# A change to a kernel

A Trainium2 kernel in Tile. Each change is traced through the code before it is run; then its result is given, and at the end why.

## The inputs

From the reference program:

~~~python
D_MODEL = 1024
BATCH = 1
SEQ = 512
DEPTH = 2
CTX_LEN = 256
GRID_W = 64
HEAD_DIM = 64
A_Q_HEADS = 6
A_KV_HEADS = 2
F_GROUPS = 4
F_GROUP_CH = 64
C_Q_HEADS = 6
C_KV_HEADS = 2
WINDOW = 128
Q_BLOCK = 128
ROPE_THETA = 10000.0
AXIS_ROT = HEAD_DIM // 2
D_FF = -(-8 * D_MODEL // (3 * 256)) * 256
NORM_EPS = 1e-6
NEG_INF = -1e30
Q_A_W = A_Q_HEADS * HEAD_DIM
KV_A_W = A_KV_HEADS * HEAD_DIM
F_W = F_GROUPS * F_GROUP_CH
Q_C_W = C_Q_HEADS * HEAD_DIM
KV_C_W = C_KV_HEADS * HEAD_DIM
IN_WIDTH = Q_A_W + 2 * KV_A_W + F_W + Q_C_W + 2 * KV_C_W
MIX_WIDTH = Q_A_W + F_W + Q_C_W
kernel_name = 'hybrid_dit_global_fourier_window_heads'
_drawn_inputs = setup_inputs
def setup_inputs(seed: int = 0) -> dict:
    key = jax.random.key(seed)
    ks = jax.random.split(key, 18)
    n = jax.random.normal
    f32 = jnp.float32
    return {
        'x': n(ks[0], (BATCH, SEQ, D_MODEL), f32),
        'c': n(ks[1], (BATCH, D_MODEL), f32),
        'ctx': n(ks[2], (BATCH, CTX_LEN, D_MODEL), f32),
        'c_ctx': n(ks[3], (D_MODEL,), f32),
        'w_ada': 0.02 * n(ks[4], (DEPTH, D_MODEL, 6 * D_MODEL), f32),
        'b_ada': 0.01 * n(ks[5], (DEPTH, 6 * D_MODEL), f32),
        'g_mix': 1.0 + 0.05 * n(ks[6], (DEPTH, D_MODEL), f32),
        'g_ffn': 1.0 + 0.05 * n(ks[7], (DEPTH, D_MODEL), f32),
        'w_in': n(ks[8], (DEPTH, D_MODEL, IN_WIDTH), f32) * D_MODEL ** -0.5,
        'q_norm': 1.0 + 0.05 * n(ks[9], (DEPTH, HEAD_DIM), f32),
        'k_norm': 1.0 + 0.05 * n(ks[10], (DEPTH, HEAD_DIM), f32),
        'sink': 0.5 * n(ks[11], (DEPTH, C_Q_HEADS), f32),
        'w_out': n(ks[12], (DEPTH, MIX_WIDTH, D_MODEL), f32) * MIX_WIDTH ** -0.5,
        'w_gate': n(ks[13], (DEPTH, D_MODEL, D_FF), f32) * D_MODEL ** -0.5,
        'w_up': n(ks[14], (DEPTH, D_MODEL, D_FF), f32) * D_MODEL ** -0.5,
        'w_down': n(ks[15], (DEPTH, D_FF, D_MODEL), f32) * D_FF ** -0.5,
        'g_final': 1.0 + 0.05 * n(ks[16], (D_MODEL,), f32),
    }
def setup_inputs(seed=0):
    import zlib
    import numpy as np
    out = dict(_drawn_inputs(seed))
    spreads = {}
    factors = {'b_ada': 3.653, 'g_mix': 4.863, 'q_norm': 8.0, 'k_norm': 8.0, 'sink': 8.0}
    for name, (base, spread) in spreads.items():
        noise = np.random.default_rng([zlib.crc32(name.encode()), seed]).standard_normal(out[name].shape)
        drawn = base * np.exp(spread * noise) if base else spread * noise
        out[name] = __import__('jax').numpy.asarray(drawn.astype(out[name].dtype))
    for name, factor in factors.items():
        out[name] = (out[name] * factor).astype(out[name].dtype)
    return out
~~~

## The kernel

This version passes the check below. Parts that the changes do not touch are left out, as marked.

~~~python
import math
from contextlib import ExitStack
import concourse.bass as bass
import concourse.tile as tile
from concourse import mybir
from concourse.masks import make_identity
from concourse._compat import with_exitstack
F32 = mybir.dt.float32
F32R = mybir.dt.float32r
BF16 = mybir.dt.bfloat16
AF = mybir.ActivationFunctionType
ALU = mybir.AluOpType
# ... lines 13 to 15 left out
P = 128
D = 1024
KB = D // P
SX = 512
SC = 256
T = SX + SC
TBX = SX // P
TBC = SC // P
TB = T // P
HD = 64
DFF = 2816
FB = DFF // P
DEPTH = 2
EPS = 1e-6
NEG = -1e30
XR = (0, SX)
CR = (SX, T)
C_COS, C_SIN, C_MLO, C_MHI, C_BDC, C_BDS = 0, 256, 512, 640, 768, 896
NCST = 1024
class Builder:
# ... lines 36 to 40 left out
        self.sm = pool(name="sm", bufs=4)
        self.wp = pool(name="wp", bufs=2)
# ... lines 43 to 46 left out
    def nm(self, s):
        self.n += 1
        return f"{s}_{self.n}"
    def const(self, shape, name, dt=F32):
        return self.cp.tile(shape, dt, name=name, tag=name)
    def lg(self):
        return self.lgp.tile([P, 2, 512], F32, name=self.nm("lg"), tag="lg")
    def mm(self):
        return self.mmp.tile([P, 512], F32, name=self.nm("mm"), tag="mm")
    def small(self, w, tag):
        return self.sm.tile([P, w], F32, name=self.nm(tag), tag=tag)
    def mm3(self, out, pairs):
        n = len(pairs)
        for i, (lh, ll, rh, rl) in enumerate(pairs):
            self.nc.tensor.matmul(out, lh, rh, start=(i == 0), stop=False)
            self.nc.tensor.matmul(out, lh, rl, start=False, stop=False)
            self.nc.tensor.matmul(out, ll, rh, start=False, stop=(i == n - 1))
    def split(self, hi, lo, src):
# ... lines 65 to 73 stand in the diff
        hs = []
        krow = src.rearrange("(k p) w -> p k w", p=P)
        step = min(nk, (2048 // w) // per * per)
        for k0 in range(0, nk, step):
            kn = min(step, nk - k0)
            r = self.raw()
            rv = r[:, 0 : kn * w].rearrange("p (k w) -> p k w", w=w)
            self.nc.sync.dma_start(rv, krow[:, k0 : k0 + kn, :])
            for s in range(0, kn, per):
                h, l = self.whl()
                n = min(per, kn - s)
                self.split(h[:, 0 : n * w], l[:, 0 : n * w], r[:, s * w : (s + n) * w])
                for j in range(n):
                    hs.append((h[:, j * w : (j + 1) * w], l[:, j * w : (j + 1) * w]))
        return hs
    def load_pair(self, src):
        r = self.raw()
        rv = r.rearrange("p (k w) -> p k w", w=256)
        self.nc.sync.dma_start(rv, src.rearrange("(k p) w -> p k w", p=P))
        return rv
    def pair_half(self, rv, j):
        h, l = self.whl()
        hv = h.rearrange("p (k w) -> p k w", w=P)
        lv = l.rearrange("p (k w) -> p k w", w=P)
        self.split(hv, lv, rv[:, :, j * P : (j + 1) * P])
        return hv, lv
    def setup(self):
        nc, a = self.nc, self.a
        self.ident = self.const([P, P], "ident")
        make_identity(nc, self.ident)
        self.identb = self.const([P, P], "identb", BF16)
# ... lines 105 to 113 left out
        self.mlo = self.const([P, P], "mlo", BF16)
        self.mhi = self.const([P, P], "mhi", BF16)
        self.bd = []
        with self.tc.tile_pool(name="su", bufs=1, reuse_waits="tile") as sp:
# ... lines 118 to 147 left out
        self.bada = [vt1[:, 48 * l : 48 * (l + 1)] for l in range(DEPTH)]
        self.gmix = [vt1[:, 96 + 8 * l : 104 + 8 * l] for l in range(DEPTH)]
        self.gffn = [vt1[:, 112 + 8 * l : 120 + 8 * l] for l in range(DEPTH)]
        self.ada = [self.const([P, 48, 2], f"ada{l}") for l in range(DEPTH)]
        self.smod = [[self.const([P, 8, 2], f"smod{l}{i}") for i in range(2)] for l in range(DEPTH)]
        self.xsc = self.dp.tile([P, KB, T], F32, name="xsc", tag="xsc")
    def layer_consts(self, l):
# ... lines 155 to 164 left out
        for i in range(2):
# ... lines 166 to 168 left out
            nc.gpsimd.tensor_tensor(c, self.cos, gb.to_broadcast([P, TBX, HD]), op=ALU.mult)
            nc.gpsimd.tensor_tensor(
                s[:, :, 0:32], self.sin[:, :, 0:32], gb[:, :, 32:64].to_broadcast([P, TBX, 32]), op=ALU.mult
            )
            nc.gpsimd.tensor_tensor(
                s[:, :, 32:64], self.sin[:, :, 32:64], gb[:, :, 0:32].to_broadcast([P, TBX, 32]), op=ALU.mult
# ... lines 175 to 209 stand in the diff
        self.nc.vector.scalar_tensor_tensor(
            self.smod[l][i], sc, 1.0, g.unsqueeze(2).to_broadcast([P, 8, 2]), op0=ALU.add, op1=ALU.mult
        )
    def sh(self, l, i, k, s):
        return self.ada[l][:, 24 * i + k, s : s + 1]
    def gt(self, l, i, k, s):
        return self.ada[l][:, 24 * i + 16 + k, s : s + 1]
    def sc(self, l, i, k, s):
        return self.smod[l][i][:, k, s : s + 1]
    def act(self):
        hi = [self.ap.tile([P, T], F32R, name=self.nm("ahi"), tag=f"ahi{k}") for k in range(KB)]
        lo = [self.ap.tile([P, T], F32R, name=self.nm("alo"), tag=f"alo{k}") for k in range(KB)]
        return hi, lo
    def rstd(self, ss, w, scale):
        ms = self.small(8, "ms")
        self.nc.vector.tensor_scalar(ms[:, 0:w], ss, scale, EPS, op0=ALU.mult, op1=ALU.add)
        r = self.small(8, "rs")
        self.nc.gpsimd.tensor_tensor(r[:, 0:w], ms[:, 0:w], self.mhalf[:, 0:w], op=ALU.pow)
# ... lines 228 to 270 stand in the diff
        if first:
            nc.scalar.square(acc[:, r0:r1], src[:, r0:r1])
            return
        sq = self.fp.tile([P, SX], F32, name=self.nm("sq"), tag="sq", bufs=2)
        nc.scalar.square(sq[:, 0 : r1 - r0], src[:, r0:r1])
        nc.vector.tensor_add(acc[:, r0:r1], acc[:, r0:r1], sq[:, 0 : r1 - r0])
    def stat_bc(self, acc, rng):
        nc = self.nc
        r0, r1 = rng
        n = (r1 - r0) // P
        ps = self.mm()
        for t in range(n):
# ... lines 283 to 289 stand in the diff
            self.ident.unsqueeze(1).to_broadcast([P, n, P]),
            r[:, 0:n].unsqueeze(2).to_broadcast([P, n, P]),
            op=ALU.mult,
        )
        bc = self.mm()
# ... lines 295 to 298 left out
    def norm_h(self, hi, lo, xt, bc, rng, l, i, s):
        nc = self.nc
        r0, r1 = rng
        w = r1 - r0
        for k in range(KB):
            shf = self.sh(l, i, k, s)
            hf = self.fp.tile([P, SX], F32, name=self.nm("hf"), tag="hf", bufs=2)
            nc.vector.scalar_tensor_tensor(
                hf[:, 0:w], xt[k][:, r0:r1], self.sc(l, i, k, s), bc, op0=ALU.mult, op1=ALU.mult
            )
            nc.scalar.activation(hi[k][:, r0:r1], hf[:, 0:w], AF.Identity, bias=shf)
# ... lines 310 to 319 stand in the diff
        for kd in "ac":
# ... lines 321 to 369 stand in the diff
        for kv in range(2):
            src = ps[64 * kv : 64 * kv + 64, 0:w]
            for half in range(2):
                nc.scalar.copy(K1[64 * half : 64 * half + 64, kv, r], src)
            nc.vector.tensor_sub(
                K2[64 * kv : 64 * kv + 64, r], src, K1[64 * kv : 64 * kv + 64, kv, r]
            )
# ... lines 377 to 390 stand in the diff
            ps.rearrange("p (h d) -> p h d", d=HD),
            r[:, 0:nh].unsqueeze(2).to_broadcast([P, nh, HD]),
            op=ALU.mult,
        )
# ... lines 395 to 416 stand in the diff
            else:
                nc.gpsimd.tensor_tensor(
                    out, y, self.g[:, i].unsqueeze(1).to_broadcast([P, nh, HD]), op=ALU.mult
# ... lines 420 to 426 stand in the diff
            else:
                nc.scalar.copy(out, src)
        if kind in ("ka", "kc"):
            V = self.V[kind[1]]
# ... lines 431 to 444 stand in the diff
        n = r1 - r0
# ... lines 446 to 470 stand in the diff
        n = (r1 - r0) // P
        t0 = r0 // P
        c0 = (0 if kd == "a" else 384) + pair * P
        ps = self.mm()
        for t in range(n):
            nc.tensor.transpose(ps[:, t * P : (t + 1) * P], self.Q[:, t0 + t, c0 : c0 + P], self.ident)
        out = []
        for j in range(2):
            h = 2 * pair + j
            kv = h // 3
# ... lines 481 to 595 stand in the diff
        full = l < DEPTH - 1
        w = self.a["w_out"][l]
        xt = [self.fp.tile([P, T], F32, name=self.nm("xt"), tag=f"x{k}", bufs=1) for k in range(KB)]
        e = T if full else SX
        for d in range(KB):
            nc.sync.dma_start(xt[d][:, 0:e], self.xsc[:, d, 0:e])
        acc = self.fp.tile([P, T], F32, name=self.nm("acc"), tag="acc", bufs=1)
        bcs = {}
        def one(d, wt, rng, s):
            r0, r1 = rng
            ps = self.mm()[:, 0 : r1 - r0]
            wh, wl = wt
# ... lines 608 to 613 left out
        for dp in range(KB // 2):
            rv = self.load_pair(w[:, dp * 256 : (dp + 1) * 256])
            for j in range(2):
# ... lines 617 to 619 left out
                if full:
                    if d < KB - 3:
                        one(d, wt, CR, 1)
                    else:
                        late.append((d, wt))
# ... lines 625 to 655 stand in the diff
                for k in range(KB):
                    for j in range(2):
                        for i in range(2):
                            o, (wh, wl) = lgs[j][:, i], ws[j][i]
# ... lines 660 to 683 stand in the diff
                    ps = self.mm()[:, 0 : r1 - r0]
                    ds = slice(d * P, (d + 1) * P)
                    self.mm3(
                        ps,
                        [
# ... lines 689 to 691 left out
                    )
                    nc.vector.scalar_tensor_tensor(
                        xt[d][:, r0:r1], ps, self.gt(l, 1, d, s), xt[d][:, r0:r1], op0=ALU.mult, op1=ALU.add
                    )
                    if p == npc - 1:
# ... lines 697 to 714 stand in the diff
                y = self.fp.tile([P, T], F32, name=self.nm("yf"), tag="u", bufs=8)
                nc.vector.scalar_tensor_tensor(
                    y[:, 0:SX], xt[d][:, 0:SX], self.gfin[:, d : d + 1], bc, op0=ALU.mult, op1=ALU.mult
                )
                ys.append(y)
            for tb in range(TBX):
                ps = self.mm()
                for j in range(4):
                    nc.tensor.transpose(ps[:, j * P : (j + 1) * P], ys[j][:, tb * P : (tb + 1) * P], self.ident)
# ... lines 724 to 755 stand in the diff
]
_OUTS = [((1, 512, 1024), "float32")]
_CONSTS = ["cst", "dcx", "dsx", "dcc", "dsc"]
@with_exitstack
def hybrid_dit_kernel(ctx: ExitStack, tc: tile.TileContext, *args):
    Builder(tc, ctx, dict(zip(_INS + _CONSTS + ["out"], args))).build()
def _constants():
# ... lines 763 to 765 left out
    rows = SX // 64
    row = np.repeat(np.arange(rows, dtype=f32), 64)
    col = np.tile(np.arange(64, dtype=f32), rows)
# ... lines 769 to 774 left out
    mlo = np.where(i[None, :] >= i[:, None], 0.0, NEG)
    mhi = np.where(i[None, :] <= i[:, None], 0.0, NEG)
    def dft(n):
# ... lines 778 to 788 left out
def kernel(**inputs):
# ... lines 790 to 797 left out
    for name, a in given.items():
        a = _np.ascontiguousarray(a)
        arrays[f"in_{name}_dram"] = a
        args.append(nc.dram_tensor(f"in_{name}_dram", a.shape, _mybir.dt.from_np(a.dtype), kind="ExternalInput").ap())
    for i, (shape, dtype) in enumerate(_OUTS):
        dt = _mybir.dt.from_np(_np.dtype(dtype))
        args.append(nc.dram_tensor(f"out_{i}_dram", shape, dt, kind="ExternalOutput").ap())
# ... lines 805 to 809 left out
~~~

## The check

Each version is built for the chip and then run in the instruction-level simulator with its race detector on. The run must end, and the outputs must be finite and agree with the reference within bounds. A version can fail by a data race, a semaphore race, a deadlock, NaN or inf, wrong values, a read of memory that it has not written, or a refusal by the build. The simulator fills memory that was never written with NaN and refuses most reads of bytes that still belong to an earlier tile. Tile gives a tile its slot at its first write; tiles of one tag take their slots in the order in which the code first writes them, while other ready work may be reordered; a deadlock over slots is found when the kernel is built. The race detector takes semaphore waits and drains, with what follows from them, as order. Queue order serves between TensorE's matmuls and transposes, except in the row-tile case below; on another engine it does not order a compute instruction's write after an earlier compute instruction's read, whatever the distance. It also counts as data races, when nothing orders them, two engines on one PSUM bank and 32-partition quadrant, reads included; two matmuls from different row tiles of one tiling mode into one bank and quadrant; and two Pool instructions in which different Q7 cores both read or both write the same 16 partitions, the cores being counted from each operand's start partition. A wait on an engine's compute instruction covers its earlier compute instructions. Most reads of SBUF or PSUM bytes last written under another tensor's name are refused, padding included.

## Change 1, to the kernel above

~~~diff
--- before.py
+++ after.py
@@ -65,9 +65,9 @@
         self.nc.scalar.copy(hi, src)
         self.nc.vector.tensor_sub(lo, src, hi)
     def whl(self, w=1024):
-        h = self.wp.tile([P, 1024], F32R, name=self.nm("wh"), tag="wh", bufs=6)
-        l = self.wp.tile([P, 1024], F32R, name=self.nm("wl"), tag="wl", bufs=6)
-        return h, l
+        return self.slot(F32R), self.slot(F32R)
+    def slot(self, dt):
+        return self.wp.tile([P, 1024], dt, name=self.nm("w"), tag="w", bufs=12)
     def raw(self):
         return self.wp.tile([P, 2048], F32, name=self.nm("raw"), tag="raw", bufs=2)
     def load_cols(self, src, nk, w, per):
@@ -175,35 +175,39 @@
             )
             self.gc.append(c)
             self.gs.append(s)
-    def adaln(self, l, g):
-        nc = self.nc
-        ps = self.mm()
+    def adaln(self, l, g, raw=None):
+        nc = self.nc
         w = self.a["w_ada"][l]
-        for k in range(KB):
-            r = self.raw()
+        st = {}
+        def step(k):
+            if k == 0:
+                st["ps"] = self.mm()
+            r = (raw or self.raw)()
             nc.sync.dma_start(r, w[k * P : (k + 1) * P, g * 2048 : (g + 1) * 2048])
             for j in range(4):
                 nc.tensor.matmul(
-                    ps[32 * j : 32 * j + 32, :],
+                    st["ps"][32 * j : 32 * j + 32, :],
                     self.ct[:, k, :],
                     r[:, j * 512 : (j + 1) * 512],
                     start=(k == 0),
                     stop=(k == KB - 1),
                     tile_position=(0, 32 * j),
                 )
-        sb = self.sm.tile([P, 512], F32, name=self.nm("asb"), tag="asb", bufs=1)
-        nc.scalar.copy(sb, ps)
-        pt = self.mm()
-        for cb in range(4):
-            nc.tensor.transpose(pt[:, cb * P : (cb + 1) * P], sb[:, cb * P : (cb + 1) * P], self.ident)
-        dst = self.ada[l][:, 16 * g : 16 * (g + 1), :].rearrange("p (j c) s -> p j c s", c=4)
-        src = pt.rearrange("p (c j s) -> p j c s", c=4, s=32)[:, :, :, 0:2]
-        b = self.bada[l][:, 16 * g : 16 * (g + 1)].rearrange("p (j c) -> p j c", c=4)
-        nc.vector.tensor_tensor(dst, src, b.unsqueeze(3).to_broadcast([P, 4, 4, 2]), op=ALU.add)
-        if g == 0:
-            self.mod(l, 0)
-        if g == 2:
-            self.mod(l, 1)
+        def last():
+            sb = self.sm.tile([P, 512], F32, name=self.nm("asb"), tag="asb", bufs=1)
+            nc.scalar.copy(sb, st["ps"])
+            pt = self.mm()
+            for cb in range(4):
+                nc.tensor.transpose(pt[:, cb * P : (cb + 1) * P], sb[:, cb * P : (cb + 1) * P], self.ident)
+            dst = self.ada[l][:, 16 * g : 16 * (g + 1), :].rearrange("p (j c) s -> p j c s", c=4)
+            src = pt.rearrange("p (c j s) -> p j c s", c=4, s=32)[:, :, :, 0:2]
+            b = self.bada[l][:, 16 * g : 16 * (g + 1)].rearrange("p (j c) -> p j c", c=4)
+            nc.vector.tensor_tensor(dst, src, b.unsqueeze(3).to_broadcast([P, 4, 4, 2]), op=ALU.add)
+            if g == 0:
+                self.mod(l, 0)
+            if g == 2:
+                self.mod(l, 1)
+        return [lambda k=k: step(k) for k in range(KB)] + [last]
     def mod(self, l, i):
         g = (self.gmix if i == 0 else self.gffn)[l]
         sc = self.ada[l][:, 24 * i + 8 : 24 * i + 16, :]
@@ -228,43 +232,45 @@
         return r
     def first_norm(self):
         nc, a = self.nc, self.a
-        xnt = [self.ip.tile([P, T], F32, name=self.nm("xnt"), tag=f"xnt{k}") for k in range(KB)]
+        ip = self.fp = self.ip
+        xt = [ip.tile([P, T], F32, name=self.nm("xt"), tag=f"xt{k}") for k in range(KB)]
         hi, lo = self.act()
-        for s, (src, (r0, r1), ntb) in enumerate(((a["x"][0], XR, TBX), (a["ctx"][0], CR, TBC))):
-            xs, xns = [], []
-            for tb in range(ntb):
-                xt = self.ip.tile([P, D], F32, name=self.nm("xin"), tag="xin", bufs=4)
-                nc.sync.dma_start(xt, src[tb * P : (tb + 1) * P, :])
-                sq = self.ip.tile([P, D], F32, name=self.nm("isq"), tag="isq", bufs=1)
-                ss = self.small(1, "iss")
-                nc.scalar.activation(sq, xt, AF.Square, accum_out=ss)
-                r = self.rstd(ss, 1, 1.0 / D)
-                xn = self.ip.tile([P, D], F32, name=self.nm("xn"), tag="xn", bufs=4)
-                nc.vector.tensor_scalar(xn, xt, r[:, 0:1], None, op0=ALU.mult)
-                xs.append(xt)
-                xns.append(xn)
-            w = r1 - r0
+        raw = lambda: ip.tile([P, 2048], F32, name=self.nm("ra"), tag="ra", bufs=3)
+        steps = self.adaln(0, 0, raw)
+        def load(src, rng, first):
+            r0, r1 = rng
+            n = (r1 - r0) // P
+            ms = self.small(8, "ims")
+            xs = []
+            for t in range(n):
+                xi = ip.tile([P, D], F32, name=self.nm("xin"), tag="xin", bufs=4)
+                nc.sync.dma_start(xi, src[t * P : (t + 1) * P, :])
+                sq = ip.tile([P, D], F32, name=self.nm("isq"), tag="isq", bufs=1)
+                nc.scalar.activation(sq, xi, AF.Square, accum_out=ms[:, t : t + 1])
+                xs.append(xi)
+            for f in first:
+                f()
             for k in range(KB):
                 ps = self.mm()
-                for tb in range(ntb):
-                    nc.tensor.transpose(ps[:, tb * P : (tb + 1) * P], xs[tb][:, k * P : (k + 1) * P], self.ident)
-                xe = self.ip.tile([P, SX], F32, name=self.nm("xe"), tag="xe", bufs=3)
-                nc.scalar.copy(xe[:, 0:w], ps[:, 0:w])
-                nc.scalar.dma_start(self.xsc[:, k, r0:r1], xe[:, 0:w])
-                ps = self.mm()
-                for tb in range(ntb):
-                    nc.tensor.transpose(ps[:, tb * P : (tb + 1) * P], xns[tb][:, k * P : (k + 1) * P], self.ident)
-                nc.vector.tensor_copy(xnt[k][:, r0:r1], ps[:, 0:w])
-        self.adaln(0, 0)
-        for s, (r0, r1) in enumerate((XR, CR)):
-            w = r1 - r0
-            for k in range(KB):
-                scl, shf = self.sc(0, 0, k, s), self.sh(0, 0, k, s)
-                nc.scalar.activation(hi[k][:, r0:r1], xnt[k][:, r0:r1], AF.Identity, bias=shf, scale=scl)
-                hf = self.ip.tile([P, SX], F32, name=self.nm("hf"), tag="hf", bufs=2)
-                nc.vector.tensor_scalar(hf[:, 0:w], xnt[k][:, r0:r1], scl, shf, op0=ALU.mult, op1=ALU.add)
-                nc.vector.tensor_sub(lo[k][:, r0:r1], hf[:, 0:w], hi[k][:, r0:r1])
-        return hi, lo
+                for t in range(n):
+                    nc.tensor.transpose(ps[:, t * P : (t + 1) * P], xs[t][:, k * P : (k + 1) * P], self.ident)
+                if k % 2:
+                    nc.scalar.copy(xt[k][:, r0:r1], ps[:, 0 : r1 - r0])
+                else:
+                    nc.vector.tensor_copy(xt[k][:, r0:r1], ps[:, 0 : r1 - r0])
+                nc.sync.dma_start(self.xsc[:, k, r0:r1], xt[k][:, r0:r1])
+            return self.bc(ms[:, 0:n], n)
+        bx = load(a["x"][0], XR, steps[0:3])
+        for f in steps[3:6]:
+            f()
+        ws = self.qkv_weights(0, 0)
+        for f in steps[6:]:
+            f()
+        self.norm_h(hi, lo, xt, bx, XR, 0, 0, 0)
+        outs = self.qkv_first(hi, lo, ws)
+        bc = load(a["ctx"][0], CR, ())
+        self.norm_h(hi, lo, xt, bc, CR, 0, 0, 1)
+        return hi, lo, ws, outs
     def stat_add(self, acc, src, rng, first):
         nc = self.nc
         r0, r1 = rng
@@ -283,7 +289,10 @@
             nc.tensor.matmul(
                 ps[:, t : t + 1], acc[:, r0 + t * P : r0 + (t + 1) * P], self.ones[:, 0:1], start=True, stop=True
             )
-        r = self.rstd(ps[:, 0:n], n, 1.0 / D)
+        return self.bc(ps[:, 0:n], n)
+    def bc(self, ss, n):
+        nc = self.nc
+        r = self.rstd(ss, n, 1.0 / D)
         dg = self.fp.tile([P, 4, P], F32, name=self.nm("dg"), tag="dg", bufs=1)
         nc.vector.tensor_tensor(
             dg[:, 0:n],
@@ -310,10 +319,32 @@
             nc.vector.scalar_tensor_tensor(
                 lo[k][:, r0:r1], hf[:, 0:w], shf, hi[k][:, r0:r1], op0=ALU.add, op1=ALU.subtract
             )
-    def qkv(self, l, hi, lo):
+    CHUNKS = (
+        ("qa", 0, 384, 2),
+        ("ka", 384, 256, 4),
+        ("kc", 1280, 256, 4),
+        ("qc", 896, 384, 2),
+        ("fb", 640, 256, 4),
+    )
+    def qkv_weights(self, l, ci):
+        kind, c0, w, per = self.CHUNKS[ci]
+        return self.load_cols(self.a["w_in"][l][:, c0 : c0 + w], KB, w, per)
+    def t2(self, shape, name, dt=F32):
+        return self.at.tile(shape, dt, name=self.nm(name), tag="s2", bufs=12)
+    def qkv_first(self, hi, lo, ws):
+        nc = self.nc
+        lgs = [self.lg(), self.lg()]
+        outs = [lgs[t // 2][:, t % 2, 0 : self.CHUNKS[0][2]] for t in range(TBX)]
+        for k in range(KB):
+            for t in range(TBX):
+                ts = slice(t * P, (t + 1) * P)
+                nc.tensor.matmul(outs[t], hi[k][:, ts], ws[k][0], start=(k == 0), stop=False)
+                nc.tensor.matmul(outs[t], hi[k][:, ts], ws[k][1], start=False, stop=False)
+                nc.tensor.matmul(outs[t], lo[k][:, ts], ws[k][0], start=False, stop=(k == KB - 1))
+        return outs
+    def qkv(self, l, hi, lo, ws, outs):
         nc = self.nc
         at = self.at
-        w_in = self.a["w_in"][l]
         full = l < DEPTH - 1
         self.Q = at.tile([P, TB, 768], F32, name=self.nm("Q"), tag="Q", bufs=1)
         self.K1, self.K2, self.V = {}, {}, {}
@@ -321,49 +352,36 @@
             self.K1[kd] = at.tile([P, 2, T], F32R, name=self.nm("K1"), tag="K1" + kd, bufs=1)
             self.K2[kd] = at.tile([P, T], F32R, name=self.nm("K2"), tag="K2" + kd, bufs=1)
             self.V[kd] = at.tile([P, TB, 2, P], F32R, name=self.nm("V"), tag="V" + kd, bufs=1)
-        self.fbt = {}
-        chunks = (
-            ("qa", 0, 384, 2, full),
-            ("ka", 384, 256, 4, True),
-            ("kc", 1280, 256, 4, True),
-            ("qc", 896, 384, 2, full),
-            ("fb", 640, 256, 4, full),
-        )
-        for ci, (kind, c0, w, per, with_ctx) in enumerate(chunks):
-            ws = self.load_cols(w_in[:, c0 : c0 + w], KB, w, per)
-            kr = None
+        self.fb = at.tile([P, TB, 256], F32, name=self.nm("fb"), tag="fb", bufs=1)
+        for ci, (kind, c0, w, per) in enumerate(self.CHUNKS):
+            with_ctx = full or kind in ("ka", "kc")
+            if ci > 0:
+                ws = self.qkv_weights(l, ci)
+            krs = None
             if kind in ("ka", "kc"):
-                kr = at.tile([P, TB, P], F32, name=self.nm("kr"), tag="t3", bufs=5)
+                kx, kc = self.t2([P, TBX, P], "kr"), self.t2([P, TBC, P], "kr")
+                krs = [kx[:, t] for t in range(TBX)] + [kc[:, t] for t in range(TBC)]
             def pairs(tb):
                 ts = slice(tb * P, (tb + 1) * P)
                 return [(hi[k][:, ts], lo[k][:, ts], ws[k][0], ws[k][1]) for k in range(KB)]
             tbs = list(range(TBX)) + (list(range(TBX, TB)) if with_ctx else [])
             if ci == 0:
-                lgs = [self.lg(), self.lg()]
-                outs = [lgs[t // 2][:, t % 2, 0:w] for t in range(TBX)]
-                prs = [pairs(t) for t in range(TBX)]
-                for k in range(KB):
-                    for t in range(TBX):
-                        lh, ll, rh, rl = prs[t][k]
-                        nc.tensor.matmul(outs[t], lh, rh, start=(k == 0), stop=False)
-                        nc.tensor.matmul(outs[t], lh, rl, start=False, stop=False)
-                        nc.tensor.matmul(outs[t], ll, rh, start=False, stop=(k == KB - 1))
                 for t in range(TBX):
-                    self.epilogue(kind, t, outs[t], kr)
+                    self.epilogue(kind, t, outs[t], krs)
                 tbs = tbs[TBX:]
             for tb in tbs:
                 ps = self.mm()[:, 0:w]
                 self.mm3(ps, pairs(tb))
-                self.epilogue(kind, tb, ps, kr)
-            if kr is not None:
+                self.epilogue(kind, tb, ps, krs)
+            if krs is not None:
                 kd = kind[1]
-                self.k_transpose(kd, kr, 0, TBX)
-                self.k_transpose(kd, kr, TBX, TBC)
-    def k_transpose(self, kd, kr, t0, n):
+                self.k_transpose(kd, krs, 0, TBX)
+                self.k_transpose(kd, krs, TBX, TBC)
+    def k_transpose(self, kd, krs, t0, n):
         nc = self.nc
         ps = self.mm()
         for t in range(n):
-            nc.tensor.transpose(ps[:, t * P : (t + 1) * P], kr[:, t0 + t, :], self.ident)
+            nc.tensor.transpose(ps[:, t * P : (t + 1) * P], krs[t0 + t], self.ident)
         r = slice(t0 * P, (t0 + n) * P)
         K1, K2 = self.K1[kd], self.K2[kd]
         w = n * P
@@ -377,14 +395,14 @@
     def head_norm(self, ps, nh):
         nc = self.nc
         w = nh * HD
-        sq = self.at.tile([P, T], F32, name=self.nm("hsq"), tag="t3", bufs=5)
+        sq = self.t2([P, 384], "hsq")
         nc.scalar.square(sq[:, 0:w], ps)
         ss = self.small(8, "hss")
         nc.vector.tensor_reduce(
             ss[:, 0:nh], sq[:, 0:w].rearrange("p (h d) -> p h d", d=HD), axis=AX.X, op=ALU.add
         )
         r = self.rstd(ss[:, 0:nh], nh, 1.0 / HD)
-        y = self.at.tile([P, T], F32, name=self.nm("y"), tag="t3", bufs=5)
+        y = self.t2([P, 384], "y")
         yv = y[:, 0:w].rearrange("p (h d) -> p h d", d=HD)
         nc.vector.tensor_tensor(
             yv,
@@ -395,22 +413,21 @@
         return yv
     def rope(self, out, y, nh, C, S, eng2, eng3):
         nc = self.nc
-        t = self.at.tile([P, T], F32, name=self.nm("rt"), tag="t3", bufs=5)
         w = nh * HD
-        t1 = t[:, 0:w].rearrange("p (h d) -> p h d", d=HD)
-        t2 = t[:, w : 2 * w].rearrange("p (h d) -> p h d", d=HD)
+        t1 = self.t2([P, 384], "t1")[:, 0:w].rearrange("p (h d) -> p h d", d=HD)
+        t2 = self.t2([P, 384], "t2")[:, 0:w].rearrange("p (h d) -> p h d", d=HD)
         bc = lambda v, n: v.unsqueeze(1).to_broadcast([P, nh, n])
         nc.vector.tensor_tensor(t1, y, bc(C, HD), op=ALU.mult)
         eng2.tensor_tensor(t2[:, :, 0:32], y[:, :, 32:64], bc(S[:, 0:32], 32), op=ALU.mult)
         eng2.tensor_tensor(t2[:, :, 32:64], y[:, :, 0:32], bc(S[:, 32:64], 32), op=ALU.mult)
         eng3.tensor_tensor(out, t1, t2, op=ALU.add)
-    def epilogue(self, kind, tb, ps, kr):
+    def epilogue(self, kind, tb, ps, krs):
         nc = self.nc
         isx = tb < TBX
         hv = lambda v: v.rearrange("p (h d) -> p h d", d=HD)
         if kind in ("qa", "ka"):
             i, nh = (0, 6) if kind == "qa" else (1, 2)
-            out = hv(self.Q[:, tb, 0:384] if kind == "qa" else kr[:, tb, :])
+            out = hv(self.Q[:, tb, 0:384] if kind == "qa" else krs[tb])
             y = self.head_norm(ps[:, 0 : nh * HD], nh)
             if isx:
                 self.rope(out, y, nh, self.gc[i][:, tb], self.gs[i][:, tb], nc.gpsimd, nc.vector)
@@ -420,7 +437,7 @@
                 )
         elif kind in ("qc", "kc"):
             nh = 6 if kind == "qc" else 2
-            out = hv(self.Q[:, tb, 384:768] if kind == "qc" else kr[:, tb, :])
+            out = hv(self.Q[:, tb, 384:768] if kind == "qc" else krs[tb])
             src = hv(ps[:, 0 : nh * HD])
             if isx:
                 self.rope(out, src, nh, self.cos[:, tb], self.sin[:, tb], nc.vector, nc.gpsimd)
@@ -431,14 +448,7 @@
             src = hv(ps[:, 128:256])
             self.split(V[:, tb, :, 0:HD], V[:, tb, :, HD:P], src)
         if kind == "fb":
-            h, l = self.fb_tile(tb)
-            self.split(h, l, ps)
-    def fb_tile(self, tb):
-        if tb // 2 not in self.fbt:
-            self.fbt[tb // 2] = tuple(
-                self.at.tile([P, 512], F32R, name=self.nm("fb"), tag="s2", bufs=7) for _ in range(2)
-            )
-        return tuple(t[:, (tb % 2) * 256 : (tb % 2) * 256 + 256] for t in self.fbt[tb // 2])
+            nc.scalar.copy(self.fb[:, tb, :], ps)
     def fourier(self, dft, rng, oh, ol):
         nc = self.nc
         r0, r1 = rng
@@ -446,25 +456,32 @@
         nb = n // P
         t0 = r0 // P
         ys = {}
-        for i in range(2):
-            ws = self.load_cols(dft[i], nb, n, 2)
-            for cb in range(2):
+        st = {}
+        def step(i, cb):
+            if not st:
+                st["h"], st["l"] = self.whl()
+                w = nb * 256
+                self.split(
+                    st["h"][:, 0:w], st["l"][:, 0:w], self.fb[:, t0 : t0 + nb, :].rearrange("p t c -> p (t c)")
+                )
+            if cb == 0:
+                st["w"] = self.load_cols(dft[i], nb, n, 2)
+            ws = st["w"]
+            ps = self.mm()[:, 0:n]
+            prs = []
+            for b in range(nb):
+                cs = slice(b * 256 + cb * P, b * 256 + (cb + 1) * P)
+                prs.append((st["h"][:, cs], st["l"][:, cs], ws[b][0], ws[b][1]))
+            self.mm3(ps, prs)
+            y = self.slot(F32R)
+            yh, yl = y[:, 0:n], y[:, n : 2 * n]
+            self.split(yh, yl, ps)
+            ys[i, cb] = (yh, yl)
+            if i == 1:
                 ps = self.mm()[:, 0:n]
-                prs = []
-                for b in range(nb):
-                    h, l = self.fb_tile(t0 + b)
-                    cs = slice(cb * P, (cb + 1) * P)
-                    prs.append((h[:, cs], l[:, cs], ws[b][0], ws[b][1]))
-                self.mm3(ps, prs)
-                yh = self.at.tile([P, T], F32R, name=self.nm("yh"), tag="t3", bufs=5)[:, 0:n]
-                yl = self.at.tile([P, T], F32R, name=self.nm("yl"), tag="t3", bufs=5)[:, 0:n]
-                self.split(yh, yl, ps)
-                ys[i, cb] = (yh, yl)
-            if i == 1:
-                for cb in range(2):
-                    ps = self.mm()[:, 0:n]
-                    self.mm3(ps, [(*self.bd[j], *ys[j, cb]) for j in range(2)])
-                    self.split(oh[3 + cb][:, r0:r1], ol[3 + cb][:, r0:r1], ps)
+                self.mm3(ps, [(*self.bd[j], *ys[j, cb]) for j in range(2)])
+                self.split(oh[3 + cb][:, r0:r1], ol[3 + cb][:, r0:r1], ps)
+        return [lambda i=i, cb=cb: step(i, cb) for i in range(2) for cb in range(2)]
     def q_pair(self, kd, pair, rng):
         nc = self.nc
         r0, r1 = rng
@@ -481,115 +498,136 @@
             hr = slice(64 * kv, 64 * kv + 64)
             lr = slice(64 - 64 * kv, 128 - 64 * kv)
             src = ps[64 * j : 64 * j + 64, 0 : n * P]
-            qt = self.at.tile([P, 512], F32R, name=self.nm("qt"), tag="s2", bufs=7)
+            qt = self.t2([P, 512], "qt", F32R)
             nc.scalar.activation(qt[hr, 0 : n * P], src, AF.Copy, scale=HD**-0.5)
             nc.vector.scalar_tensor_tensor(
                 qt[lr, 0 : n * P], src, HD**-0.5, qt[hr, 0 : n * P], op0=ALU.mult, op1=ALU.subtract
             )
             out.append(qt)
         return out
-    def head(self, kd, h, qt, rng, of):
-        nc = self.nc
-        isx = rng == XR
+    def soft(self, kd, h, qt, isx):
+        nc = self.nc
         nq = TBX if isx else TBC
         kv = h // 3
         hr = slice(64 * kv, 64 * kv + 64)
-        K1, K2, V = self.K1[kd], self.K2[kd], self.V[kd]
+        K1, K2 = self.K1[kd], self.K2[kd]
         sunk = kd == "c"
         neg = self.small(4, "neg")
         den = self.small(4, "den")
-        ptiles, col = [], []
-        for qb in range(nq):
-            if isx:
+        rows = []
+        if isx:
+            for qb in range(nq):
                 L = self.lg().rearrange("p a b -> p (a b)")
                 b0, b1 = (0, TBX - 1) if not sunk else (max(0, qb - 1), min(TBX - 1, qb + 1))
                 nl = b1 - b0 + 1
                 s0 = 512 - nl * P
-                segs = [(s0, b0 * P, nl * P), (512, SX, SC)]
-                cmap = {b: s0 + (b - b0) * P for b in range(b0, b1 + 1)}
-                cmap.update({TBX + j: 512 + j * P for j in range(TBC)})
-                e = 768
-            else:
-                L = self.mm()
-                s0, e = 0, SC
-                segs = [(0, SX, SC)]
-                cmap = {TBX + j: j * P for j in range(TBC)}
-            qs = slice(qb * P, (qb + 1) * P)
-            for c0, k0, w in segs:
-                nc.tensor.matmul(L[:, c0 : c0 + w], qt[:, qs], K1[:, kv, k0 : k0 + w], start=True, stop=False)
-                if sunk and isx and c0 < 512:
-                    for b, m in ((qb - 1, self.mlo), (qb + 1, self.mhi)):
-                        if b0 <= b <= b1:
-                            nc.tensor.matmul(
-                                L[:, cmap[b] : cmap[b] + P], self.identb, m, start=False, stop=False
-                            )
-                nc.tensor.matmul(L[:, c0 : c0 + w], qt[hr, qs], K2[hr, k0 : k0 + w], start=False, stop=True)
-            lv = L[:, s0:e]
+                cmap = {b: (b - b0) * P for b in range(b0, b1 + 1)}
+                cmap.update({TBX + j: (nl + j) * P for j in range(TBC)})
+                qs = slice(qb * P, (qb + 1) * P)
+                for c0, k0, w in ((s0, b0 * P, nl * P), (512, SX, SC)):
+                    o = L[:, c0 : c0 + w]
+                    nc.tensor.matmul(o, qt[:, qs], K1[:, kv, k0 : k0 + w], start=True, stop=False)
+                    if sunk and c0 < 512:
+                        for b, m in ((qb - 1, self.mlo), (qb + 1, self.mhi)):
+                            if b0 <= b <= b1:
+                                nc.tensor.matmul(
+                                    o[:, cmap[b] : cmap[b] + P], self.identb, m, start=False, stop=False
+                                )
+                    nc.tensor.matmul(o, qt[hr, qs], K2[hr, k0 : k0 + w], start=False, stop=True)
+                w = (nl + TBC) * P
+                pt = self.slot(F32)[:, 0:w]
+                rows.append((L[:, s0:768], pt, cmap))
+        else:
+            L = self.mm()
+            pt = self.slot(F32)
+            for qb in range(nq):
+                qs = slice(qb * P, (qb + 1) * P)
+                o = L[:, qb * SC : (qb + 1) * SC]
+                nc.tensor.matmul(o, qt[:, qs], K1[:, kv, SX:T], start=True, stop=False)
+                nc.tensor.matmul(o, qt[hr, qs], K2[hr, SX:T], start=False, stop=True)
+                rows.append((o, pt[:, qb * SC : (qb + 1) * SC], {TBX + j: j * P for j in range(TBC)}))
+        for qb, (lv, pt, cmap) in enumerate(rows):
             ng = neg[:, qb : qb + 1]
             nc.vector.tensor_reduce(ng, lv, axis=AX.X, op=ALU.max, negate=True)
             if sunk:
                 nc.vector.tensor_tensor(ng, ng, self.nsink[:, h : h + 1], op=ALU.min)
-            pt = self.wp.tile([P, 1024], F32, name=self.nm("p"), tag="wh", bufs=6)
-            nc.scalar.activation(pt[:, 0 : e - s0], lv, AF.Exp, bias=ng, accum_out=den[:, qb : qb + 1])
-            ptiles.append((pt, e - s0))
-            col.append({b: v - s0 for b, v in cmap.items()})
+            nc.scalar.activation(pt, lv, AF.Exp, bias=ng, accum_out=den[:, qb : qb + 1])
         if sunk:
             es = self.small(4, "es")
             nc.scalar.activation(es[:, 0:nq], neg[:, 0:nq], AF.Exp, bias=self.sink[:, h : h + 1])
             nc.vector.tensor_add(den[:, 0:nq], den[:, 0:nq], es[:, 0:nq])
         rc = self.small(4, "rc")
         nc.vector.reciprocal(rc[:, 0:nq], den[:, 0:nq])
-        for qb in range(nq):
-            pt, w = ptiles[qb]
-            nc.gpsimd.tensor_tensor(
-                pt[:, 0:w], pt[:, 0:w], rc[:, qb : qb + 1].to_broadcast([P, w]), op=ALU.mult
-            )
+        for qb, (lv, pt, cmap) in enumerate(rows):
+            nc.gpsimd.tensor_tensor(pt, pt, rc[:, qb : qb + 1].to_broadcast(list(pt.shape)), op=ALU.mult)
+        return [(pt, cmap) for _, pt, cmap in rows]
+    def combine(self, kd, h, isx, rows, of):
+        nc = self.nc
+        nq = len(rows)
+        kv = h // 3
+        V = self.V[kd]
         kbs = list(range(TBX, TB)) + (list(range(TBX)) if isx else [])
         po = self.mm()
         for i, kb in enumerate(kbs):
-            qbs = [q for q in range(nq) if kb in col[q]]
+            qbs = [q for q in range(nq) if kb in rows[q][1]]
             ps = self.mm()
             for q in qbs:
-                pt, c = ptiles[q][0], col[q][kb]
+                pt, c = rows[q][0], rows[q][1][kb]
                 nc.tensor.transpose(ps[:, q * P : (q + 1) * P], pt[:, c : c + P], self.ident)
             r = slice(qbs[0] * P, (qbs[-1] + 1) * P)
-            tt = self.wp.tile([P, 2, 512], F32R, name=self.nm("th"), tag="wl", bufs=6)
-            th, tl = tt[:, 0], tt[:, 1]
+            tt = self.slot(F32R)
+            th, tl = tt[:, 0:512], tt[:, 512:1024]
             self.split(th[:, r], tl[:, r], ps[:, r])
             nc.tensor.matmul(po[:, r], V[:, kb, kv, :], th[:, r], start=(i == 0), stop=False)
             nc.tensor.matmul(po[:, r], V[:, kb, kv, :], tl[:, r], start=False, stop=(i == len(kbs) - 1))
         w = nq * P
-        tmp = self.at.tile([64, 512], F32, name=self.nm("ot"), tag="s2", bufs=7)
+        tmp = self.t2([64, 512], "ot")
         nc.scalar.copy(tmp[:, 0:w], po[64:128, 0:w])
         ro = slice(64 * (h % 2), 64 * (h % 2) + 64)
         nc.vector.tensor_add(of[ro, 0:w], po[0:64, 0:w], tmp[:, 0:w])
-    def head_pair(self, kd, pair, rng, oh, ol):
-        qts = self.q_pair(kd, pair, rng)
-        of = self.at.tile([P, T], F32, name=self.nm("of"), tag="t3", bufs=5)
-        for j in range(2):
-            self.head(kd, 2 * pair + j, qts[j], rng, of)
-        kb = pair + (0 if kd == "a" else 5)
-        r0, r1 = rng
-        self.split(oh[kb][:, r0:r1], ol[kb][:, r0:r1], of[:, 0 : r1 - r0])
-    def attention(self, l):
+    def attention(self, l, fill):
         full = l < DEPTH - 1
         a = self.a
         oh, ol = self.act()
-        for pair in range(3):
-            self.head_pair("a", pair, XR, oh, ol)
-            if pair == 0:
-                if full:
-                    self.fourier((a["dcc"], a["dsc"]), CR, oh, ol)
-                self.fourier((a["dcx"], a["dsx"]), XR, oh, ol)
-            else:
-                if l == 0 or pair == 2:
-                    self.adaln(l, pair)
-        for pair in range(3):
-            self.head_pair("c", pair, XR, oh, ol)
+        steps = []
         if full:
-            for kd in "ac":
-                for pair in range(3):
-                    self.head_pair(kd, pair, CR, oh, ol)
+            steps += self.fourier((a["dcc"], a["dsc"]), CR, oh, ol)
+        steps += self.fourier((a["dcx"], a["dsx"]), XR, oh, ol)
+        for f in fill:
+            steps += f
+        jobs = [("a", h, True) for h in range(6)] + [("c", h, True) for h in range(6)]
+        if full:
+            jobs = [(kd, h, False) for kd in "ac" for h in range(6)] + jobs
+        per = -(-len(steps) // (len(jobs) - 2))
+        queue, used = [], 0
+        qts = {}
+        ofs = {}
+        def finish():
+            kd, h, isx, rows, n = queue.pop(0)
+            key = (kd, h // 2, isx)
+            if h % 2 == 0:
+                ofs[key] = self.t2([P, 512], "of")
+            of = ofs[key]
+            self.combine(kd, h, isx, rows, of)
+            if h % 2 == 1:
+                kb = h // 2 + (0 if kd == "a" else 5)
+                r0, r1 = XR if isx else CR
+                self.split(oh[kb][:, r0:r1], ol[kb][:, r0:r1], of[:, 0 : r1 - r0])
+            for f in steps[0:per]:
+                f()
+            del steps[0:per]
+            return n
+        for kd, h, isx in jobs:
+            n = TBX if isx else 1
+            while queue and used + n > 8:
+                used -= finish()
+            if h % 2 == 0:
+                qts = dict(enumerate(self.q_pair(kd, h // 2, XR if isx else CR)))
+            queue.append((kd, h, isx, self.soft(kd, h, qts[h % 2], isx), n))
+            used += n
+        while queue:
+            finish()
+        assert not steps
         return oh, ol
     def w_out(self, l, oh, ol):
         nc = self.nc
@@ -625,31 +663,46 @@
         bx = self.stat_bc(acc, XR)
         for d, wt in late:
             one(d, wt, CR, 1)
+        ws = self.gate_up(l, 0)
         hi, lo = self.act()
         self.norm_h(hi, lo, xt, bx, XR, l, 1, 0)
-        if full:
-            bc = self.stat_bc(acc, CR)
-            self.norm_h(hi, lo, xt, bc, CR, l, 1, 1)
-        return xt, hi, lo
-    def ffn(self, l, xt, hi, lo, mid):
+        def ctx_part():
+            if full:
+                bc = self.stat_bc(acc, CR)
+                self.norm_h(hi, lo, xt, bc, CR, l, 1, 1)
+        return xt, hi, lo, ws, ctx_part
+    def gate_up(self, l, p):
+        cs = slice(p * 256, (p + 1) * 256)
+        rg = self.load_pair(self.a["w_gate"][l][:, cs])
+        ru = self.load_pair(self.a["w_up"][l][:, cs])
+        return [(self.pair_half(rg, j), self.pair_half(ru, j)) for j in range(2)]
+    def ffn(self, l, xt, hi, lo, ws, ctx_part, fill):
         nc = self.nc
         full = l < DEPTH - 1
-        wg, wu, wd = (self.a[n][l] for n in ("w_gate", "w_up", "w_down"))
+        wd = self.a["w_down"][l]
         rngs = [(XR, 0)] + ([(CR, 1)] if full else [])
         npc = FB // 2
         acc = self.fp.tile([P, T], F32, name=self.nm("acc"), tag="acc", bufs=1)
         for p in range(npc):
             cs = slice(p * 256, (p + 1) * 256)
-            rg = self.load_pair(wg[:, cs])
-            ru = self.load_pair(wu[:, cs])
-            ws = []
-            for j in range(2):
-                ws.append((self.pair_half(rg, j), self.pair_half(ru, j)))
+            if p > 0:
+                ws = self.gate_up(l, p)
             us = [
                 tuple(self.fp.tile([P, T], F32R, name=self.nm("u"), tag="u", bufs=8) for _ in range(2))
                 for _ in range(2)
             ]
-            lgs = []
+            def products(gu, j, r0, r1):
+                for i in range(2):
+                    wh, wl = ws[j][i]
+                    self.mm3(
+                        gu[:, i], [(wh[:, k], wl[:, k], hi[k][:, r0:r1], lo[k][:, r0:r1]) for k in range(KB)]
+                    )
+            def gated(gu, j, r0, r1):
+                sl = self.fp.tile([P, SX], F32, name=self.nm("sl"), tag="sl", bufs=2)[:, 0 : r1 - r0]
+                nc.scalar.activation(sl, gu[:, 0], AF.Silu)
+                nc.vector.tensor_tensor(sl, sl, gu[:, 1], op=ALU.mult)
+                uh, ul = us[j]
+                self.split(uh[:, r0:r1], ul[:, r0:r1], sl)
             if p == 0:
                 lgs = [self.lg(), self.lg()]
                 r0, r1 = XR
@@ -660,24 +713,16 @@
                             nc.tensor.matmul(o, wh[:, k], hi[k][:, r0:r1], start=(k == 0), stop=False)
                             nc.tensor.matmul(o, wh[:, k], lo[k][:, r0:r1], start=False, stop=False)
                             nc.tensor.matmul(o, wl[:, k], hi[k][:, r0:r1], start=False, stop=(k == KB - 1))
-            for (r0, r1), s in rngs:
-                n = r1 - r0
                 for j in range(2):
-                    if s == 0 and p == 0:
-                        gu = lgs[j]
-                    else:
-                        gu = self.lg() if s == 0 else self.mm().rearrange("p (a b) -> p a b", a=2)
-                        for i in range(2):
-                            wh, wl = ws[j][i]
-                            self.mm3(
-                                gu[:, i],
-                                [(wh[:, k], wl[:, k], hi[k][:, r0:r1], lo[k][:, r0:r1]) for k in range(KB)],
-                            )
-                    sl = self.fp.tile([P, SX], F32, name=self.nm("sl"), tag="sl", bufs=2)[:, 0:n]
-                    nc.scalar.activation(sl, gu[:, 0], AF.Silu)
-                    nc.vector.tensor_tensor(sl, sl, gu[:, 1], op=ALU.mult)
-                    uh, ul = us[j]
-                    self.split(uh[:, r0:r1], ul[:, r0:r1], sl)
+                    gated(lgs[j], j, r0, r1)
+                ctx_part()
+            for j in range(2):
+                for (r0, r1), s in rngs:
+                    if p == 0 and s == 0:
+                        continue
+                    gu = self.lg() if s == 0 else self.mm().rearrange("p (a b) -> p a b", a=2)
+                    products(gu, j, r0, r1)
+                    gated(gu, j, r0, r1)
             wd2 = self.load_cols(wd[cs, :], 2, D, 1)
             for (r0, r1), s in rngs:
                 for d in range(KB):
@@ -697,18 +742,21 @@
                         self.stat_add(acc, xt[d], (r0, r1), d == 0)
                         if full and s == 0:
                             nc.sync.dma_start(self.xsc[:, d, r0:r1], xt[d][:, r0:r1])
-            if p in mid:
-                mid[p]()
-        return acc
-    def next_norm(self, l, xt, acc):
+                if p == npc - 1 and s == 0:
+                    bx = self.stat_bc(acc, XR)
+            if p < npc - 1 and fill:
+                fill.pop(0)()
+        return acc, bx
+    def next_norm(self, l, xt, acc, bx):
+        ws = self.qkv_weights(l, 0)
         hi, lo = self.act()
-        for s, rng in enumerate((XR, CR)):
-            bc = self.stat_bc(acc, rng)
-            self.norm_h(hi, lo, xt, bc, rng, l, 0, s)
-        return hi, lo
-    def final(self, xt, acc):
-        nc = self.nc
-        bc = self.stat_bc(acc, XR)
+        self.norm_h(hi, lo, xt, bx, XR, l, 0, 0)
+        outs = self.qkv_first(hi, lo, ws)
+        bc = self.stat_bc(acc, CR)
+        self.norm_h(hi, lo, xt, bc, CR, l, 0, 1)
+        return hi, lo, ws, outs
+    def final(self, xt, bc):
+        nc = self.nc
         for g in range(2):
             ys = []
             for d in range(4 * g, 4 * g + 4):
@@ -724,32 +772,30 @@
                 o = self.fp.tile([P, 512], F32, name=self.nm("o"), tag="fo", bufs=4)
                 nc.scalar.copy(o, ps)
                 nc.sync.dma_start(self.a["out"][0, tb * P : (tb + 1) * P, g * 512 : (g + 1) * 512], o)
-    def attn_pool(self):
-        return self.tc.tile_pool(name="at", bufs=7, reuse_waits="tile")
     def build(self):
         tc = self.tc
+        pools = ExitStack()
+        def scope(name):
+            pools.close()
+            return pools.enter_context(tc.tile_pool(name=name, bufs=1, reuse_waits="tile"))
         self.setup()
         self.layer_consts(0)
-        with tc.tile_pool(name="ip", bufs=1, reuse_waits="tile") as ip:
-            self.ip = ip
-            hi, lo = self.first_norm()
+        self.ip = scope("ip")
+        state = self.first_norm()
         for l in range(DEPTH):
-            with tc.tile_pool(name="at", bufs=7, reuse_waits="tile") as at:
-                self.at = at
-                self.qkv(l, hi, lo)
-                oh, ol = self.attention(l)
-            with tc.tile_pool(name="fp", bufs=1, reuse_waits="tile") as fp:
-                self.fp = fp
-                xt, hi, lo = self.w_out(l, oh, ol)
-                mid = {}
-                if l + 1 < DEPTH:
-                    mid = {2: lambda: self.adaln(l + 1, 0), 5: lambda: self.adaln(l + 1, 1)}
-                    mid[7] = lambda: self.layer_consts(l + 1)
-                acc = self.ffn(l, xt, hi, lo, mid)
-                if l + 1 < DEPTH:
-                    hi, lo = self.next_norm(l + 1, xt, acc)
-                else:
-                    self.final(xt, acc)
+            self.at = scope("at")
+            self.qkv(l, *state)
+            more = l + 1 < DEPTH
+            oh, ol = self.attention(l, [self.adaln(l, g) for g in (1, 2)])
+            self.fp = scope("fp")
+            xt, *state = self.w_out(l, oh, ol)
+            acc, bx = self.ffn(l, xt, *state, self.adaln(l + 1, 0) if more else [])
+            if more:
+                self.layer_consts(l + 1)
+                state = self.next_norm(l + 1, xt, acc, bx)
+            else:
+                self.final(xt, bx)
+        pools.close()
 _INS = [
     "x", "c", "ctx", "c_ctx", "w_ada", "b_ada", "g_mix", "g_ffn", "w_in", "q_norm", "k_norm",
     "sink", "w_out", "w_gate", "w_up", "w_down", "g_final",
~~~

### Trace

1. The hunks, in order.
- `whl`/`slot`: tags `wh` and `wl` (6 + 6) become one tag `w` with 12 slots of 4 KiB.
- `adaln`: returns 8 `step` closures and `last`; `st["ps"]` (tag `mm`) stays open across them.
- `first_norm`: normalises through `norm_h`; new tags `ra`, `ims`, `xt{k}`; `self.fp = self.ip`.
- `stat_bc`/`bc`: the tail is made its own method.
- `qkv_weights`, `t2`, `qkv_first`, `qkv`, `k_transpose`, `head_norm`, `rope`, `epilogue`: tag `t3` goes, `s2` gets 12 slots, `kr` is two tiles, `self.fb` is plain F32.
- `fourier`: returns 4 closures; `h`, `l`, `ws` and `y` are all in tag `w`.
- `soft`/`combine`/`attention`: heads queue with a budget `used <= 8`; P tiles and `tt` are in tag `w`.
- `w_out`, `gate_up`, `ffn`, `next_norm`, `final`, `build`: earlier weight loads, `ctx_part`, `fill`, pools through an `ExitStack`.

2. `adaln` holds one `mm` slot over other work. Does that starve `mm`? The pool line is left out. The old `head` already kept `po` open over six `ps` tiles. `lg` takes two banks and two `lg` tiles are live in the old `qkv`, so `mm` has at most 4 slots. A held tile therefore does not block a rotation. The new demand in a combine is `po`, one `ps` and the adaln `ps`: three. No fault is established here.

3. Step counts. In `ffn`, `npc = 11` and `p < npc - 1` gives 10 pops for 9 closures, so all run. In `attention` of layer 0 the steps are 4 + 4 + 9 + 9 = 26 and there are 24 jobs, so `per = ceil(26/22) = 2`, and 24 finishes cover 26. In layer 1 there are 4 + 18 = 22 steps, 12 jobs and `per = 3`. `assert not steps` holds in both. g = 1 and g = 2 are now run in attention for every layer, before `w_out` reads gates. That closes the question of unwritten modulation.

4. `first_norm`. `ims` columns 0 to n-1 are written by `accum_out`, and `bc(ms[:, 0:n], n)` reads only those. `xt` is fully written before `norm_h` reads its range. `adaln(0, 0)` is complete through `steps[6:]` before `norm_h` reads the shift. The `w` demand there is `qkv_weights(0, 0)`: `step = min(8, 5 // 2 * 2) = 4`, so two loads of two pairs, 8 slots, under 12. This part closes.

5. Space. In `at`, `t3` 15 KiB and `s2` 14 KiB become `s2` 24 KiB and `fb` 6 KiB, a growth of 1 KiB. `ip` goes from 70 KiB to 24 + 16 + 4 + 24 + 4 + 2 = 74 KiB, below `at`. The full total needs omitted lines, so it cannot be formed.

6. Now the 12 `w` slots in layer 0's `attention`, where `jobs` starts with twelve context heads, each `n = 1`. In `soft`, the context case takes one `pt = self.slot(F32)` holding both query blocks. Jobs 0 to 7 fill the queue: `used = 8`, and 8 `w` slots are live, one per queued head, until that head's `combine` transposes them.

7. Job 8: `8 + 1 > 8`, so `finish()` runs `combine` on job 0. It needs `tt` slots with 4 free, and that works. `pt` of job 0 is released, leaving 7. Then two closures run, context `step(0, 0)` and `step(0, 1)`.
- `step(0, 0)`: `self.whl()` takes `h`, `l` (9 held). `load_cols(dft[0], 2, 256, 2)`: step is `min(2, 8) = 2`, one `whl`, 11 held. `y = self.slot(F32R)` makes 12.
- `step(0, 1)`: it reads the same `ws`. After its `mm3` the two weight slots are free, so 10 are held; its `y` makes 11.
The 11 are 7 P tiles, `h`, `l`, `y` of (0, 0) and `y` of (0, 1). Then `soft` for job 8 takes one: 12 of 12, `used = 8`.

8. Could any of the four fourier slots be free by then? `h` and `l` are read again by `step(1, cb)`. Both `y` tiles are read by `self.mm3(ps, [(*self.bd[j], *ys[j, cb]) ...])` when `i == 1`. Those closures run only at the following `finish()`, after its `combine`, and `step(1, 0)` itself begins with a `load_cols` that needs `w` slots later in the tag's order. None is free.

9. Job 9: `used + 1 = 9 > 8`, so `finish()` runs `combine` on job 1. `kbs` is `[4, 5]`. For kb 4 the transposes of `pt` go into `ps`, then `tt = self.slot(F32R)` is first written by `self.split(th[:, r], tl[:, r], ps[:, r])`. It is the thirteenth `w` tile; it has no slot.

10. Can reordering rescue it? A slot would come free if `pt` of job 1 got its last read, the kb 5 transposes, before `tt` was written. Those transposes first-write the second `ps`, a tile of tag `mm`. In code order the `mm` first writes are: `ps` for kb 4, then `po` (by `matmul(po[:, r], V..., th[:, r], start=(i == 0) ...)`), then `ps` for kb 5. Tiles of one tag are first written in code order, so `ps` for kb 5 waits on `po`. `po` needs `th`, `th` is in `tt`, and `tt` needs a `w` slot. The other seven P tiles are transposed only by later combines, whose `ps` tiles come later still in the `mm` order. The cycle is closed: `tt` waits for `pt`, `pt` for the kb 5 `ps`, that `ps` for `po`, and `po` for `tt`.

11. Does an earlier slot release depend on the unseen pool arguments? `wp` sets `bufs=12` on the tile itself, and `reuse_waits` on other pools changes no count. Neither the number of slots nor the set of live readers rests on omitted lines.

12. Remaining places, briefly. Context `L` holds two groups in one `mm` bank; by the Trainium skill's page on PSUM a start flag clears the whole bank's written bits in the quadrants touched, not data. The first group is finished before the second starts, since TensorE writes land in issue order, so values stand. The Pool multiply by `rc` has SBUF operands only, which is legal. `fb` context blocks are written when `full`, and layer 1 reads only blocks 0 to 3. `ffn` weights take 8 slots and `wd2` 4, and each set has readers ahead of the next. The `ExitStack` closes each pool before opening the next, and can be reused after `close()`.

13. Weighing. The budget of 8 P tiles leaves four `w` slots, and the paused context Fourier transform keeps exactly four (`h`, `l` and two `y`) across the next `combine`, which needs a fifth. The cycle in step 10 follows from the counts and the first-write order and leaves no schedule free, so it is met while the build assigns slots, before any simulated value. The forecast is a slot deadlock in layer 0's attention, at the second `finish()`.

Verdict before the run: it deadlocks (chance of passing: 7 in 100).

### Result

The version deadlocked.

~~~text
DeadlockException: Deadlock detected!
Tile raw_416_2042 (needed by I-2043, InstDMACopy from kernel.py::81) is waiting for a slot of tag 'raw' of pool 'wp' (bufs=2); all of that tag's slots are held by raw_368_1858, raw_392_1948.
Tile w_364_1840 (needed by I-1841, InstTensorCopy from kernel.py::65) is waiting for a slot of tag 'w' of pool 'wp' (bufs=12); all of that tag's slots are held by w_294_1609, w_302_1634, w_307_1650, w_315_1675, w_320_1691, w_328_1716, w_334_1737, w_344_1776, w_345_1777, w_350_1793, w_352_1803, w_359_1818.
If the tiles on a line above must be live at the same time, raise bufs= for their tag or give some of them another tag.
  line 851, in kernel: with _tile.TileContext(nc) as tc:
~~~

## Trying a fix

Step 9 found it: w_364_1840 is job 1's first `tt`, barred by seven queued P tiles (w_294 to w_334), Fourier's w_344, w_345, w_350, w_352, and job 8's w_359. The raw line follows from it. Running Fourier before any P tile also cures layer 1's thirteenth slot.

~~~diff
--- before.py
+++ after.py
@@ -594,4 +594,6 @@
             steps += self.fourier((a["dcc"], a["dsc"]), CR, oh, ol)
         steps += self.fourier((a["dcx"], a["dsx"]), XR, oh, ol)
+        while steps:
+            steps.pop(0)()
         for f in fill:
             steps += f
~~~

Alone, the larger Fourier transform peaks at nine `w` slots: `h`, `l`, four weights and three `y`. The heads then meet only adaln closures, which take no `w` slot, so eight P tiles leave four for `tt`. The 18 closures get `per` 1 over 24 finishes and 2 over 12. No space is added. An `mm` shortage, the omitted space total or a fault hidden behind this one remains the risk. Chance of passing: 77 in 100.

The patched version passed the check.

The check passed, which confirms that the `w` slots suffice once every Fourier closure runs before the first P tile; the patched version was not run on a chip. The patch cures the fault. It gives up spreading Fourier closures between heads, while the adaln closures still fill those gaps. Layer 1 calls the same patched lines, so its shortage needs no second edit, but no run tested that case alone.

## Why change 1 failed

The rule is that tiles of one tag are first written in code order. It is a rule of Tile, given under the check, and the messages do not print it. `while queue and used + n > 8` budgets P tiles alone. Before the change the P tiles had tag `wh` and `tt` had `wl`, the Fourier `yh` and `yl` had `t3`, and each transform ran whole between two head pairs.

On a chip. The build stops while the instructions are being ordered, so no program exists and nothing reaches a chip.

The trace in hindsight. The forecast of a slot deadlock was right. Step 7 decided it with its count of twelve, and steps 9 and 10 named the waiting tile and the cycle; these hold. The message bears step 11 out: it prints `bufs=12` and the twelve holders. Step 2 rested on the left-out pool line for `mm`, and step 5 could not form a full total. The patched version keeps those lines and passes, so neither stopped it. The trace did not foresee the `raw` line, and it did not count layer 1's Fourier tiles against its heads.

To carry over. When work split into closures is interleaved with queued jobs on one shared tag, count the tiles that a closure holds, paused or running, together with the queue's own, and check that the next scratch tile of a job or a closure still has a slot.
